# Hybrid transformer stack: attention, retention, feed-forward and gated linear-attention mixers

A Trainium2 kernel in raw Bass, and a series of changes to it. Each change is traced through the code, then its result is given.

Each engine has a `Queue` of recorded steps. A `do` on any queue increments that queue's semaphore, and on `dve`, `act` and `pool` every `do` first waits for the queue's own count, so those three engines finish instructions in recorded order. Weight units are split into a high and a low part and fed to `feature_major` or `token_major` products, which accumulate in eight PSUM banks handed out by `take()`; `bank_free` records each bank's last reader, and `held` marks banks whose contents are still to be read. In a layer, generator steps of the `rv` and `rg` products fill the tensor queue between the `scores`, `turn_probs` and `values` stages of attention. Retention, the output product, the feed-forward and the mixers follow, with `fence()` between phases that reuse the same SBUF bytes.

## The inputs

The reference program's inputs, by name, type and shape:

~~~text
x: float32 [1, 512, 1024]
positions: int32 [512]
norm_gain: float32 [2, 1024]
w_in: float32 [2, 1024, 4096]
w_out: float32 [2, 1024, 1024]
rel_bias: float32 [2, 8, 513]
final_gain: float32 [1024]
norm_ffn1_2: float32 [1, 1024]
ffn1_w_in_2: float32 [1, 1024, 5632]
ffn1_w_out_2: float32 [1, 2816, 1024]
norm_mix_2: float32 [1, 1024]
w_in_2: float32 [1, 1024, 3344]
w_out_2: float32 [1, 1024, 1024]
pool_w_2: float32 [1, 4, 64, 64]
pool_b_2: float32 [1, 256]
pool_scale_2: float32 [1, 256]
hgrn_lb_logits_2: float32 [1, 256]
hgrn_norm_2: float32 [1, 256]
rwkv_mu_2: float32 [1, 1024]
rwkv_w0_2: float32 [1, 256]
rwkv_w2_2: float32 [1, 64, 256]
rwkv_a0_2: float32 [1, 256]
rwkv_a2_2: float32 [1, 64, 256]
rwkv_g2_2: float32 [1, 128, 256]
rwkv_k_k_2: float32 [1, 256]
rwkv_k_a_2: float32 [1, 256]
rwkv_r_k_2: float32 [1, 256]
rwkv_ln_w_2: float32 [1, 256]
rwkv_ln_b_2: float32 [1, 256]
gla_w2_2: float32 [1, 16, 256]
gla_b_2: float32 [1, 256]
gla_norm_2: float32 [1, 256]
norm_ffn2_2: float32 [1, 1024]
ffn2_w_in_2: float32 [1, 1024, 5632]
ffn2_w_out_2: float32 [1, 2816, 1024]
norm_final_2: float32 [1024]
~~~

## The kernel

This version passes the check below. Parts that the changes do not touch are left out, as marked.

~~~python
import math
from contextlib import ExitStack
import concourse.bass as bass
import numpy as np
from concourse import mybir
F32 = mybir.dt.float32
F32R = mybir.dt.float32r
I32 = mybir.dt.int32
ALU = mybir.AluOpType
ACT = mybir.ActivationFunctionType
AX_X = mybir.AxisListType.X
P = 128
SEQ = 512
D = 1024
KT = D // P
TT = SEQ // P
CHUNK = 64
CLIP = 256
ATT_HEADS, ATT_DIM = 8, 64
RET_HEADS, RET_DIM = 4, 128
EPS = 1e-6
GN_EPS = 64e-5
NEG_INF = -1e30
D_FF = 2816
FT = D_FF // P
G = 256
UNIT = 1024
RAW = 4
SPLIT = 3
BANKS = 8
LEVELS = (64, 32, 16, 8, 4, 2, 1)
HALF_E = math.exp(-0.5)
ROUND = 12582912.0
COLS = {}
# ... lines 35 to 39 left out
N_COLS = sum(n for _, n in COLS.values())
SHARED = {"ident": (0, 128), "inv_freq": (128, 64)}
N_SHARED = 192
MIXER = {"same_head": (0, 128), "before": (128, 128), "upto": (256, 128), "pairs": (384, 7 * 128),
         "pairs_ts": (384 + 896, 128), "restart": (1408, 512), "inv_count": (1920, 1024)}
N_MIXER = 1920
class Queue:
    def __init__(self, sem, chained=False):
        self.sem, self.count, self.steps, self.waited = sem, 0, [], {}
        self.chained = chained
    def wait(self, *tokens):
        for token in tokens:
            if token is None:
                continue
            sem, value = token
            if value > self.waited.get(sem, 0):
                self.waited[sem] = value
                self.steps.append(lambda eng, s=sem, v=value: eng.wait_ge(s, v))
    def do(self, emit, *tokens):
        self.wait(*tokens)
        if self.chained:
            self.wait(self.now())
        self.count += 1
        self.steps.append(lambda eng: emit(eng).then_inc(self.sem, 1))
        return (self.sem, self.count)
    def quiet(self, emit, *tokens):
        self.wait(*tokens)
        self.steps.append(emit)
    def dma(self, emit, sem, value, *tokens):
        self.wait(*tokens)
        self.steps.append(lambda eng: emit(eng).then_inc(sem, 16))
        return (sem, value)
    def now(self):
        return (self.sem, self.count) if self.count else None
    def run(self, eng):
        for step in self.steps:
            step(eng)
# ... lines 77 to 86 left out
    def mixer_tiles(*tiles):
        return [t["w_mix_f"][f] for f in tiles]
    def mixer_group(g):
        return [t["w_mix_tok"][g, u] for u in range(4)]
# ... lines 91 to 99 left out
def build(nc, t):
    with ExitStack() as ctx:
        def sbuf(name, shape, dt=F32):
            return ctx.enter_context(nc.sbuf_tensor(f"sb_{name}", shape, dt))
        def sem(name):
            return ctx.enter_context(nc.semaphore(name))
        pe, dve, act, pool, sp = (Queue(sem(f"done_{n}"), n in ("dve", "act", "pool")) for n in ("pe", "dve", "act", "pool", "sp"))
        class Region:
            def __init__(self, at, end):
                self.at, self.end = -(-at // 32) * 32, end
            def room(self, name, *shape, dt=F32):
                names[name] = names.get(name, 0) + 1
                size = -(-int(np.prod(shape)) * 4 // 32) * 32
                assert self.at + size <= self.end, (name, self.at + size, self.end)
                h = nc.alloc_sbuf_tensor_at(f"sb_{name}_{names[name]}", [P, *shape], dt, offset=self.at)
                self.at += size
                return h[(slice(None),) * (1 + len(shape))]
# ... lines 117 to 137 left out
        banks = [ctx.enter_context(nc.psum_tensor(f"bank{i}", [P, 512], F32)) for i in range(BANKS)]
        def col(name, i, rows=slice(0, P)):
            at = COLS[name][0] + i
            return cols[rows, at:at + 1]
# ... lines 142 to 151 left out
        def psum_group(i, out, pairs, *tokens):
            pe.wait(*bank_free[i])
            pe.wait(*tokens)
            for n, (lhsT, rhs) in enumerate(pairs):
                first, last = n == 0, n == len(pairs) - 1
                emit = (lambda e, o=out, l=lhsT, r=rhs, f=first, z=last:
                        e.matmul(o, l, r, start=f, stop=z))
                if last:
                    return pe.do(emit)
                pe.quiet(emit)
# ... lines 162 to 180 left out
        def split_unit():
            n = len(parts)
            src, token = loaded[n]
            width, slot = src.shape[-1], n % SPLIT
            high, low = w_high[:, slot, 0:width], w_low[:, slot, 0:width]
            rounded = copy_act(high, src, token, split_free[slot])
            raw_free[n % RAW] = tt(dve, low, src, high.bitcast(F32), ALU.subtract, rounded)
            parts.append((high, low, raw_free[n % RAW]))
            if len(loaded) < len(order):
                load_unit()
        def split_ahead():
            while len(parts) < min(used[0] + SPLIT, len(order)):
                split_unit()
# ... lines 194 to 201 left out
        def run_products(slot, emits):
            for emit in emits[:-1]:
                pe.quiet(emit)
            split_free[slot] = pe.do(emits[-1])
            return split_free[slot]
        def feature_major(n_units, k_tiles, rhs, *tokens):
            i, k = take(), 0
            pe.wait(*bank_free[i])
            pe.wait(*tokens)
            for _ in range(n_units):
                slot, (high, low, ready) = next_unit()
                pe.wait(ready)
                n_tiles = high.shape[-1] // P
                for j in range(n_tiles):
                    c = slice(j * P, (j + 1) * P)
                    *v, made = rhs(k)
                    pe.wait(made)
                    passes = list(three_passes(banks[i][:, :], (high[:, c], low[:, c]), v, k == 0,
                                               k == k_tiles - 1))
                    k += 1
                    if j < n_tiles - 1:
                        for emit in passes:
                            pe.quiet(emit)
                done = run_products(slot, passes)
            return i, done
        def token_major(pieces):
            out = [take() for _ in range(TT)]
            held.update(out)
            for i in out:
                pe.wait(*bank_free[i])
            pe.wait(xg_made[-1])
            for u in range(KT // 2):
                slot, (high, low, ready) = next_unit()
                pe.wait(ready)
                emits = []
                for j in range(2):
                    k, c = 2 * u + j, slice(j * 512, (j + 1) * 512)
                    for tile, i in enumerate(out):
                        r = slice(tile * P, (tile + 1) * P)
                        emits += three_passes(banks[i][:, :], (xg_high[:, k, r], xg_low[:, k, r]),
                                              (high[:, c], low[:, c]), k == 0, k == KT - 1)
                n = len(emits) // pieces
                for piece in range(pieces - 1):
                    for emit in emits[piece * n:(piece + 1) * n]:
                        pe.quiet(emit)
                    yield
                done = run_products(slot, emits[(pieces - 1) * n:])
                if u < KT // 2 - 1:
                    yield
            token_major_result[:] = [out, done]
        token_major_result = []
        xg_made = [None] * KT
        def xg_tile(k):
            return xg_high[:, k, :], xg_low[:, k, :], xg_made[k]
        def fence():
            ends = [q.now() for q in (pe, dve, act, pool)]
            for q in (dve, act, pool):
                q.wait(*ends)
        def phase():
            fence()
            return Region(phase_at, stay.end)
        def copy_act(out, in_, *tokens, func=ACT.Identity, scale=1.0, bias=0.0, accum=None):
            return act.do(lambda e: e.activation(out, in_, func, bias=bias, scale=scale,
                                                 accum_out=accum), *tokens)
        def tt(q, out, a, b, op, *tokens):
            return q.do(lambda e: e.tensor_tensor(out, a, b, op), *tokens)
        def ts(q, out, a, s1, s2, op0, op1, *tokens):
            return q.do(lambda e: e.tensor_scalar(out, a, s1, s2, op0, op1), *tokens)
        def stt(out, a, s, b, op0, op1, *tokens):
            return dve.do(lambda e: e.scalar_tensor_tensor(out=out, in0=a, scalar=s, in1=b, op0=op0,
                                                           op1=op1), *tokens)
        def recip(out, in_, *tokens):
            return dve.do(lambda e: e.reciprocal(out, in_), *tokens)
        def split_from_bank(high, low, i, *tokens):
            src = banks[i][:, :]
            if len(high.shape) == 3:
                src = src.rearrange("p (f c) -> p f c", c=P)
            rounded = copy_act(high, src, *tokens)
            bank_free[i] = [tt(dve, low, src, high.bitcast(F32), ALU.subtract, rounded)]
            return bank_free[i][0]
        cols_sem, fixed_sem = sem("cols_load"), sem("fixed_loads")
        cols_in = sp.dma(lambda e: e.dma_start(cols, t["cols"]), cols_sem, 16)
        load_unit()
        x_loaded = []
# ... lines 286 to 300 left out
        summed = [None, None]
        def square_in(f, *tokens, adder=pool):
            if f == 0:
                summed[0] = copy_act(square_sum, x[:, f, :], *tokens, summed[1], func=ACT.Square)
            else:
                squared = copy_act(square[:, f % 2, :], x[:, f, :], *tokens, square_free[f % 2],
                                   func=ACT.Square)
                square_free[f % 2] = summed[0] = tt(adder, square_sum, square_sum, square[:, f % 2, :],
                                                    ALU.add, squared, summed[0])
        def finish_norm():
            b = take()
            for tile in range(TT):
                summed[1] = psum_group(b, banks[b][:, tile:tile + 1],
                                       [(square_sum[:, tile * P:(tile + 1) * P], ones[:, 0:1])], summed[0])
            root = copy_act(inv_rms_t, banks[b][:, 0:TT], summed[1], dve.now(), func=ACT.Sqrt,
                            scale=1.0 / D, bias=EPS)
            bank_free[b] = [root]
            side = recip(inv_rms_t, inv_rms_t, root)
            diagonal = square[:, 0, :].rearrange("p (a b) -> p a b", b=P)
            spread = tt(dve, diagonal, ident.unsqueeze(1).to_broadcast([P, TT, P]),
                        inv_rms_t.unsqueeze(2).to_broadcast([P, TT, P]), ALU.mult, *square_free)
            i = take()
            square_free[0] = psum_group(i, banks[i][:, :], [(ones, square[:, 0, :])], spread)
            done = copy_act(inv_rms, banks[i][:, :], square_free[0])
            bank_free[i] = [done]
            return done, side
        def gained(f, gain, *tokens):
            high = copy_act(xg_high[:, f, :], x[:, f, :], *tokens, scale=col(gain, f))
            xg_made[f] = stt(xg_low[:, f, :], x[:, f, :], col(gain, f), xg_high[:, f, :].bitcast(F32),
                             ALU.mult, ALU.subtract, high)
        def norm_of_stream(gain, ready):
            for f in range(KT):
                gained(f, gain, ready(f), pe_used_xg[0])
            sum_squares()
# ... lines 335 to 338 left out
        def normalise(gain, follow, rms_done):
            for f in range(KT):
                follow(f, stt(x[:, f, :], x[:, f, :], col(gain, f), inv_rms, ALU.mult, ALU.mult,
                             rms_done))
        def output_product(n_units, rhs, k_tiles, factor, next_gain, *tokens):
            for f in range(KT):
                i, done = feature_major(n_units, k_tiles, rhs, *tokens)
                added = stt(x[:, f, :], banks[i][:, :], factor, x[:, f, :], ALU.mult, ALU.add, done)
                bank_free[i] = [added]
                if next_gain:
                    gained(f, next_gain, added, pe_used_xg[0])
                square_in(f, added)
        pe_used_xg = [None]
        strip_sem, decay_sem = [sem(f"strips_{i}") for i in range(2)], sem("decays")
        split_unit()
        norm_of_stream("gain0", lambda f: x_loaded[f])
        for q in (pe, dve, act, pool):
            q.wait(fixed_in)
        def rotary_tables(region):
            pos_f = small[:, 0:TT]
            TWO_PI = 2 * math.pi
            part1 = 6.28125
            part2 = round((TWO_PI - part1) * 2 ** 21) / 2 ** 21
            part3 = TWO_PI - part1 - part2
            ready = dve.do(lambda e: e.tensor_copy(pos_f, positions[:, :]))
            angle, turns = region.room("angle", TT, 64), region.room("turns", TT, 64)
            for tile in range(TT):
                made = ts(dve, angle[:, tile, :], shared[:, 128:192], pos_f[:, tile:tile + 1], None,
                          ALU.mult, ALU.bypass, ready)
            made = ts(dve, turns, angle, 1.0 / TWO_PI, ROUND, ALU.mult, ALU.add, made)
            made = ts(dve, turns, turns, ROUND, None, ALU.subtract, ALU.bypass, made)
            for part in (part1, part2, part3):
                made = stt(angle, turns, -part, angle, ALU.mult, ALU.add, made)
            made = ts(dve, angle, angle, math.pi * (1 - 1e-7), -math.pi * (1 - 1e-7), ALU.min, ALU.max, made)
            sin_plus = copy_act(sin2[:, :, 64:128], angle, made, func=ACT.Sin)
            sin_minus = copy_act(sin2[:, :, 0:64], angle, func=ACT.Sin, scale=-1.0)
            absolute = copy_act(turns, angle, made, func=ACT.Abs)
            cos_a = copy_act(cos2[:, :, 0:64], turns, absolute, func=ACT.Sin, scale=-1.0, bias=math.pi / 2)
            rotary = copy_act(cos2[:, :, 64:128], turns, absolute, func=ACT.Sin, scale=-1.0,
                              bias=math.pi / 2)
            return rotary
        rotary = []
        def layer(n, next_gain):
            region = phase()
            tok = {name: region.room(name, TT, 512) for name in ("av", "ag", "rq", "rk", "rv", "rg")}
            att_at = region.at
            att2 = region.room("att", 2, 1280)
            prob = Region(att_at, region.at).room("prob", 4, SEQ)
            rot = region.room("rot", 3, SEQ)
            decays = region.room("decays", RET_HEADS, SEQ)
            y_at = region.at
            qT = region.room("qT", 4, SEQ)
            kT = region.room("kT", 4, SEQ)
            strips = region.room("strips", 4, SEQ)
            probT = region.room("probT", 2, SEQ)
            decays_in = pool.dma(lambda e: e.dma_start(decays, t["decays"]), decay_sem, 16 * (n + 1))
            def load_strips(half, *tokens):
                loaded = pool.dma(lambda e: e.dma_start(strips, t["strips"][n, half]),
                                  strip_sem[half], 16 * (n + 1), *tokens)
                return pool.do(lambda e: e.memset(strips[0:64, :, 448:512], NEG_INF), loaded)
            strips_in = [load_strips(0), None]
            products = [feature_major(1, KT, xg_tile) for _ in range(2)]
            rms_done, side = finish_norm()
            for f in range(8):
                i, done = products[f] if f < 2 else feature_major(1, KT, xg_tile)
                out = qT[:, f, :] if f < 4 else kT[:, f - 4, :]
                qk_done = stt(out, banks[i][:, :], ATT_DIM ** -0.5 if f < 4 else 1.0, inv_rms,
                              ALU.mult, ALU.mult, done, rms_done)
                bank_free[i] = [qk_done]
            landed = {}
            def group_steps(names, pieces):
                for name in names:
                    yield from token_major(pieces)
                    out, done = token_major_result
                    for tile, i in enumerate(out):
                        landed[name] = copy_act(tok[name][:, tile, :], banks[i][:, :], done, side,
                                                func=ACT.Silu if name == "ag" else ACT.Identity,
                                                scale=inv_rms_t[:, tile:tile + 1])
                        bank_free[i] = [landed[name]]
                        held.discard(i)
                        if pieces > 1 and tile < TT - 1:
                            yield
                    pe_used_xg[0] = done
                    yield
            turned, rot_free = {}, [None, None]
            def rotate(name, tile):
                src = tok[name][:, tile, :].rearrange("p (h d) -> p h d", d=P)
                a, b, r = (rot[:, s, :].rearrange("p (h d) -> p h d", d=P) for s in range(3))
                c = cos2[:, tile, :].unsqueeze(1).to_broadcast([P, 4, P])
                s_lo = sin2[:, tile, 0:64].unsqueeze(1).to_broadcast([P, 4, 64])
                s_hi = sin2[:, tile, 64:128].unsqueeze(1).to_broadcast([P, 4, 64])
                tt(dve, a, src, c, ALU.mult, landed[name], rotary[0])
                tt(dve, b[:, :, 0:64], src[:, :, 64:128], s_lo, ALU.mult)
                tt(dve, b[:, :, 64:128], src[:, :, 0:64], s_hi, ALU.mult)
                return tt(dve, r, a, b, ALU.add, rot_free[0])
            def turn_rotated(name, tile, rotated):
                i = take()
                rot_free[0] = transposes(
                    i, [(banks[i][:, h * P:(h + 1) * P], rot[:, 2, h * P:(h + 1) * P])
                        for h in range(4)], rotated)
                turned[name] = copy_act(tok[name][:, tile, :], banks[i][:, :], rot_free[0])
                bank_free[i] = [turned[name]]
            if n == 0:
                rotary.append(rotary_tables(Region(att_at, stay.end)))
            for _ in group_steps(("rq",), 1):
                pass
            for name, before in (("rk", "rq"), ("av", "rk")):
                steps = group_steps((name,), 1)
                for tile in range(TT):
                    rotated = rotate(before, tile)
                    next(steps)
                    turn_rotated(before, tile, rotated)
                for _ in steps:
                    pass
            for _ in group_steps(("ag",), 1):
                pass
            filler = group_steps(("rv", "rg"), 3)
            steps = [(h, q) for h in range(ATT_HEADS) for q in range(TT)]
            state = {}
            def scores(h, q):
                r = slice(64 * (h % 2), 64 * (h % 2) + 64)
                i = take()
                keys = (q + 1) * P
                done = psum_group(i, banks[i][:, 0:keys],
                                  [(qT[r, h // 2, q * P:(q + 1) * P], kT[r, h // 2, 0:keys])], qk_done)
                if (h, q) == (4, 0):
                    strips_in[1] = load_strips(1, state[(3, 3)]["biased"])
                s = state[(h, q)] = {}
                buf = (h * TT + q) % 4
                stat = 8 + 4 * ((h * TT + q) % 4)
                s["p"], s["stat"] = prob[:, buf, 0:keys], stat
                before = state.get(prev(h, q, 4))
                s["biased"] = dve.do(lambda e: e.tensor_tensor_reduce(
                    out=s["p"], in0=banks[i][:, 0:keys], in1=strips[:, h % 4, 512 - keys:512],
                    scale=1.0, scalar=-3e38, op0=ALU.add, op1=ALU.max,
                    accum_out=small[:, stat:stat + 1]), done, strips_in[h // 4],
                    before and before["turned"])
                bank_free[i] = [s["biased"]]
                minus = ts(dve, small[:, stat + 1:stat + 2], small[:, stat:stat + 1], -1.0, None,
                           ALU.mult, ALU.bypass, s["biased"])
                s["exp"] = copy_act(s["p"], s["p"], minus, func=ACT.Exp,
                                    bias=small[:, stat + 1:stat + 2], accum=small[:, stat + 2:stat + 3])
            def prev(h, q, n):
                k = h * TT + q - n
                return (k // TT, k % TT)
            def turn_probs(h, q):
                s = state[(h, q)]
                i = take()
                s["turned"] = transposes(i, [(banks[i][:, k * P:(k + 1) * P],
                                              s["p"][:, k * P:(k + 1) * P]) for k in range(q + 1)],
                                         s["exp"])
                before = state.get(prev(h, q, 2))
                s["buf"] = probT[:, (h * TT + q) % 2, :]
                s["probT"] = copy_act(s["buf"][:, 0:(q + 1) * P], banks[i][:, 0:(q + 1) * P],
                                      s["turned"], before and before["used"])
                bank_free[i] = [s["probT"]]
                s["inv"] = recip(small[:, s["stat"] + 3:s["stat"] + 4],
                                 small[:, s["stat"] + 2:s["stat"] + 3], s["exp"])
            def values(h, q):
                s = state[(h, q)]
                i = take()
                s["used"] = psum_group(i, banks[i][:, 0:ATT_DIM],
                                       [(s["buf"][:, k * P:(k + 1) * P],
                                         tok["av"][:, k, h * ATT_DIM:(h + 1) * ATT_DIM])
                                        for k in range(q + 1)], s["probT"], landed["av"])
                gate = tok["ag"][:, q, h * ATT_DIM:(h + 1) * ATT_DIM]
                s["out"] = stt(gate, banks[i][:, 0:ATT_DIM], small[:, s["stat"] + 3:s["stat"] + 4], gate,
                               ALU.mult, ALU.mult, s["used"], s["inv"], landed["ag"])
                bank_free[i] = [s["out"]]
            for n_step in range(len(steps) + 3):
                if n_step < len(steps):
                    scores(*steps[n_step])
                if n_step:
                    next(filler, None)
                if n_step >= 3:
                    values(*steps[n_step - 3])
                if 2 <= n_step < len(steps) + 2:
                    turn_probs(*steps[n_step - 2])
            for _ in filler:
                pass
            att_out = state[steps[-1]]["out"]
            offs = [0, 512, 896, 1152]
            att_free, weighted = [None, None], {}
            ret_out = None
            def ret_scores(h):
                att = att2[:, h % 2, :]
                for j in range(TT):
                    width = (TT - j) * P
                    i = take()
                    kh = tok["rk"][:, j, h * P:(h + 1) * P]
                    qh = tok["rq"][:, j:TT, h * P:(h + 1) * P]
                    done = psum_group(i, banks[i][:, 0:width].rearrange("p (a b) -> p a b", b=P),
                                      [(kh, qh)], turned["rk"], turned["rq"])
                    weighted[h] = tt(dve, att[:, offs[j]:offs[j] + width], banks[i][:, 0:width],
                                     decays[:, h, 0:width], ALU.mult, done, decays_in, att_free[h % 2])
                    bank_free[i] = [weighted[h]]
            def ret_values(h):
                att = att2[:, h % 2, :]
                i = take()
                held.add(i)
                for q in range(TT):
                    done = psum_group(i, banks[i][:, q * P:(q + 1) * P],
                                      [(att[:, offs[j] + (q - j) * P:offs[j] + (q - j + 1) * P],
                                        tok["rv"][:, j, h * P:(h + 1) * P]) for j in range(q + 1)],
                                      weighted[h], landed["rv"])
                att_free[h % 2] = done
                stat = 32 + 12 * h
                ss, root, inv = (small[:, stat + 4 * k:stat + 4 * k + 4] for k in range(3))
                for q in range(TT):
                    summed = copy_act(rot[:, 0, q * P:(q + 1) * P], banks[i][:, q * P:(q + 1) * P],
                                      done, rot_free[0], func=ACT.Square, accum=ss[:, q:q + 1])
                rooted = copy_act(root, ss, summed, func=ACT.Sqrt, scale=1.0 / RET_DIM, bias=EPS)
                inverted = recip(inv, root, rooted)
                for q in range(TT):
                    normed = copy_act(rot[:, 1, q * P:(q + 1) * P], banks[i][:, q * P:(q + 1) * P], inverted,
                                      rot_free[1], scale=inv[:, q:q + 1])
                bank_free[i] = [normed]
                held.discard(i)
                gate = tok["rg"][:, :, h * P:(h + 1) * P]
                rot_free[1] = tt(pool, gate, gate, rot[:, 1, :].rearrange("p (a b) -> p a b", b=P),
                                 ALU.mult, normed, gated)
                return rot_free[1]
            over = Region(y_at, stay.end)
            y_high, y_low = (over.room(part, KT, SEQ, dt=F32R) for part in ("y_high", "y_low"))
            def turn_output(half, name, tile, made):
                i = take()
                done = transposes(i, [(banks[i][:, f * P:(f + 1) * P],
                                       tok[name][:, tile, f * P:(f + 1) * P]) for f in range(4)], made)
                part = (slice(None), slice(4 * half, 4 * half + 4), slice(tile * P, (tile + 1) * P))
                return split_from_bank(y_high[part], y_low[part], i, done)
            gated = copy_act(tok["rg"].rearrange("p a b -> p (a b)"), tok["rg"].rearrange("p a b -> p (a b)"),
                             landed["rg"], func=ACT.Silu)
            for h in range(RET_HEADS + 1):
                if h < RET_HEADS:
                    ret_scores(h)
                    att_turned = turn_output(0, "ag", h, att_out)
                if h:
                    ret_out = ret_values(h - 1)
            for tile in range(TT):
                ret_turned = turn_output(1, "rg", tile, ret_out)
            output_product(1, lambda k: (y_high[:, k, :], y_low[:, k, :],
                                         att_turned if k < 4 else ret_turned), KT, 1.0, next_gain)
        layer(0, "gain1")
        layer(1, None)
# ... lines 583 to 585 left out
        def feed_forward(which, next_gain):
            region = phase()
            h_high, h_low = (region.room(part, FT, SEQ, dt=F32R) for part in ("h_high", "h_low"))
            gate = region.room("gate", 2, SEQ)
            up = region.room("up", 2, SEQ)
            h_made = []
            for f in range(FT):
# ... lines 593 to 595 left out
                if f == 0:
                    rms_done, _ = finish_norm()
                gated = tt(dve, gate[:, b, :], banks[ig][:, :], inv_rms, ALU.mult, gate_done, rms_done)
                bank_free[ig] = [gated]
                silu = copy_act(gate[:, b, :], gate[:, b, :], gated, func=ACT.Silu)
                upped = tt(dve, up[:, b, :], banks[iu][:, :], inv_rms, ALU.mult, up_done)
                bank_free[iu] = [upped]
                product = tt(dve, up[:, b, :], gate[:, b, :], up[:, b, :], ALU.mult, silu, upped)
                rounded = copy_act(h_high[:, f, :], up[:, b, :], product)
                h_made.append(tt(dve, h_low[:, f, :], up[:, b, :], h_high[:, f, :].bitcast(F32),
# ... lines 606 to 608 left out
        def over_tiles(ap, n=TT):
            return ap.unsqueeze(1).to_broadcast([P, n, ap.shape[-1]])
        def mixers():
# ... lines 612 to 626 left out
            def table(name):
                at, n = MIXER[name]
                return mixer[:, at:at + n]
# ... lines 630 to 643 left out
            def projected():
                return early.pop(0) if early else feature_major(1, KT, xg_tile)
# ... lines 646 to 667 left out
            def pool_outputs():
                for f in range(2):
                    for r in (slice(0, 64), slice(64, 128)):
                        i = take()
                        done = psum_group(i, banks[i][r, :], [(pool_w[r, f, :], window[r, f, :])], pooled)
                        bank_free[i] = [ts(dve, y_pool[r, f, :], banks[i][r, :], col("pool_b", f, r),
                                           col("pool_scale", f, r), ALU.add, ALU.mult, done)]
# ... lines 675 to 679 left out
            def head_tile(h):
                return slice(64 * (h % 2), 64 * (h % 2) + 64), h // 2
# ... lines 682 to 687 left out
            def pairs(m):
                n = LEVELS.index(m)
                return table("pairs")[:, n * P:(n + 1) * P]
            def pair_mask(m):
                v = halves(pairs(m), m, True)
                return v.unsqueeze(1).to_broadcast([P, TT, v.shape[1], m])
# ... lines 694 to 730 left out
                def scores(n):
                    m, e = levels[n], E2[n % 2]
                    for h in range(4):
                        r, g = head_tile(h)
                        i = take()
                        if m <= 64:
                            for tile in range(TT):
                                et = e[r, g, tile * P:(tile + 1) * P]
                                out = banks[i][:, tile * 64:(tile + 1) * 64]
                                done = psum_group(i, out.rearrange("p (n c) -> p n c", c=m),
                                                  [(et, halves(et, m, True))], *factors[n])
                            data = banks[i][:, 0:256].rearrange("p (t n c) -> p t n c", t=TT, c=m)
                            out = halves(near[:, h, :], m, True, "p (t n c) -> p t n c")
                            bank_free[i] = [dve.do(lambda e, o=out, d=data, m=m: e.copy_predicated(
                                o, pair_mask(m).bitcast(I32), d), done)]
                        elif m == 128:
                            for n_far, key in enumerate((0, 2)):
                                done = psum_group(i, banks[i][:, n_far * P:(n_far + 1) * P],
                                                  [(e[r, g, key * P:(key + 1) * P],
                                                    e[r, g, (key + 1) * P:(key + 2) * P])], *factors[n])
                            bank_free[i] = [copy_act(far[:, h, 0:256], banks[i][:, 0:256], done)]
                        else:
                            for key in range(2):
                                done = psum_group(i, banks[i][:, key * 256:(key + 1) * 256],
                                                  [(e[r, g, key * P:(key + 1) * P], e[r, g, 256:512])],
                                                  *factors[n])
                            bank_free[i] = [copy_act(far[:, h, 256:768], banks[i][:, :], done)]
                    e_free[n % 2] = done
# ... lines 759 to 804 left out
            def value_steps(name, func):
                yield from token_major(1)
                out, done = token_major_result
                v2 = operands[name][3]
                for tile, i in enumerate(out):
                    s = inv_rms_t[:, tile:tile + 1]
                    copy_act(v2[:, tile, 0:G], banks[i][:, 0:G], done, norms[1], scale=s)
                    v_done[name] = copy_act(v2[:, tile, G:], banks[i][:, G:], func=func, scale=s)
                    bank_free[i] = [v_done[name]]
                    held.discard(i)
                yield
# ... lines 816 to 845 left out
            def gla_steps():
                q2, k2, c2, _ = operands["gla"]
                for f in range(2):
                    i, done = projected()
                    bank_free[i] = [stt(q2[:, f, :], banks[i][:, :], 0.125, inv_rms, ALU.mult, ALU.mult,
                                        done)]
                    yield
                    i, done = projected()
                    bank_free[i] = [tt(dve, k2[:, f, :], banks[i][:, :], inv_rms, ALU.mult, done)]
                    yield
                i, done = projected()
                ga = ga_sb[0:16, :]
                ga_done = tt(dve, ga, banks[i][0:16, :], inv_rms[0:16, :], ALU.mult, done)
                bank_free[i] = [ga_done]
                for f in range(2):
                    size = operands["gla"][3][:, f, :]
                    i = take()
                    done = psum_group(i, banks[i][:, :], [(gla_w2[0:16, f * P:(f + 1) * P], ga)], ga_done)
                    low = ts(dve, c2[:, f, :], banks[i][:, :], col("gla_b", f), 0.0, ALU.add, ALU.min, done)
                    sized = copy_act(size, banks[i][:, :], low, func=ACT.Abs, bias=col("gla_b", f))
                    bank_free[i] = [sized]
                    copy_act(size, size, func=ACT.Exp, scale=-1.0)
                    logs = copy_act(size, size, func=ACT.Ln, bias=1.0)
                    tt(dve, c2[:, f, :], c2[:, f, :], size, ALU.subtract, logs)
                    ts(dve, c2[:, f, :], c2[:, f, :], 1.0 / 16, None, ALU.mult, ALU.bypass)
                yield
            values_h, others = value_steps("hgrn", ACT.Sigmoid), gla_steps()
            values_g = value_steps("gla", ACT.Silu)
            def fill_hgrn(n):
                if n == 0:
                    next(values_h)
                    next(values_h)
                    pool_outputs()
                elif n != 7:
                    next(values_h if n < 3 else others if n < 9 else values_g)
            finish_hgrn = linear_attention("hgrn", y_tok["hgrn"], fill_hgrn)
            region = Region(first_at, second_at)
            mixed = region.room("mixed", 8, SEQ)
            shifted = region.room("shifted", 2, SEQ)
            keep = small[:, 100:108]
            kept = ts(dve, keep, cols[:, COLS["rwkv_mu"][0]:COLS["rwkv_mu"][0] + 8], -1.0, 1.0, ALU.mult,
                      ALU.add)
            mix = [None]
            def rwkv_steps():
                for f in range(8):
                    i, done = projected()
                    s = shifted[:, f % 2, :]
                    scaled = tt(dve, s, banks[i][:, :], inv_rms, ALU.mult, done, act.now())
                    bank_free[i] = [scaled]
                    own = copy_act(mixed[:, f, :], s, scaled, kept, scale=keep[:, f:f + 1])
                    mix[0] = stt(mixed[:, f, 1:], s[:, 0:SEQ - 1], col("rwkv_mu", f), mixed[:, f, 1:],
                                 ALU.mult, ALU.add, own)
                    yield
            projections = rwkv_steps()
            free_xg = Region(xg_at, phase_at)
# ... lines 901 to 909 left out
            g_tok = Region(stay.end - kept_bytes, stay.end).room("g_tok", TT, G)
            rr, rk, rv = mixed[:, 0:2, :], mixed[:, 2:4, :], mixed[:, 4:6, :]
            prepared = {}
            def operand_steps():
# ... lines 914 to 1016 left out
            XT, AT, X = (region.room(n, 4, TT * P) for n in ("XT", "AT", "X"))
# ... lines 1018 to 1039 left out
            def tile_of(ap):
                return lambda tile: ap[:, tile * P:(tile + 1) * P]
            cols64 = lambda b, tile: b[:, tile * 64:(tile + 1) * 64]
            HEADS = range(4)
# ... lines 1044 to 1168 left out
            U = kkE.rearrange("p a b -> p (a b)").rearrange("p (a b) -> p a b", b=G)
# ... lines 1170 to 1301 left out
def constants():
# ... lines 1303 to 1314 left out
    def put(name, a):
        at, n = MIXER[name]
        mixer[:, at:at + n] = a.reshape(a.shape[0], n)
    put("same_head", (r // 64 == c // 64).astype(f32))
    put("before", ((r // 64 == c // 64) & (r < c)).astype(f32))
# ... lines 1320 to 1327 left out
    put("inv_count", (1.0 / count).astype(f32))
    return shared, decays, mixer
def layouts(inputs):
    a = {k: np.asarray(v) for k, v in inputs.items()}
    def tiles(w, m=P):
        k, n = w.shape
        return w.reshape(k // P, P, n // m, m).transpose(2, 1, 0, 3).reshape(n // m, P, -1)
    def groups(w):
        k, n = w.shape
        return w.reshape(k // 256, 2, P, n // 512, 512).transpose(3, 0, 2, 1, 4).reshape(
            n // 512, k // 256, P, 1024)
    out = {"xT": a["x"][0].T.reshape(KT, P, SEQ).transpose(1, 0, 2),
           "positions": a["positions"].astype(np.int32).reshape(TT, P).T}
    w_in = a["w_in"]
    out["w_qk"] = np.stack([tiles(w[:, 0:1024]) for w in w_in])
    order = (4, 5, 2, 3, 6, 7)
    out["w_tok"] = np.stack([np.concatenate([groups(w[:, 512 * g:512 * g + 512]) for g in order])
                             for w in w_in])
    out["w_out"] = np.stack([tiles(w) for w in a["w_out"]])
    r = a["rel_bias"]
    distance = np.arange(P)[:, None] + (SEQ - P) - np.arange(SEQ)[None, :]
    strips = r[:, :, np.clip(distance, -CLIP, CLIP) + CLIP]
    out["strips"] = strips.reshape(2, 2, 4, P, SEQ).transpose(0, 1, 3, 2, 4)
    ffn = [(a["ffn1_w_in_2"][0], a["ffn1_w_out_2"][0]), (a["ffn2_w_in_2"][0], a["ffn2_w_out_2"][0])]
    out["w_ffn_in"] = np.stack([np.stack([tiles(w[:, :D_FF]), tiles(w[:, D_FF:])], 1)
                                .reshape(2 * FT, P, UNIT) for w, _ in ffn])
    out["w_ffn_out"] = np.stack([tiles(w) for _, w in ffn])
    named = {"gain0": a["norm_gain"][0], "gain1": a["norm_gain"][1], "final_gain": a["final_gain"],
             "norm_ffn1": a["norm_ffn1_2"], "norm_mix": a["norm_mix_2"], "norm_ffn2": a["norm_ffn2_2"],
             "norm_final": a["norm_final_2"], "pool_b": a["pool_b_2"], "pool_scale": a["pool_scale_2"],
             "rwkv_mu": a["rwkv_mu_2"], "rwkv_w0": a["rwkv_w0_2"], "rwkv_a0": a["rwkv_a0_2"],
             "rwkv_k_k": a["rwkv_k_k_2"], "rwkv_k_a": a["rwkv_k_a_2"], "rwkv_r_k": a["rwkv_r_k_2"],
             "gla_b": a["gla_b_2"], "lb_logits": a["hgrn_lb_logits_2"]}
    out["cols"] = np.concatenate([named[k].reshape(n, P).T for k, (_, n) in COLS.items()], axis=1)
    out["shared"], out["decays"], out["mixer"] = constants()
    w = a["w_in_2"][0]
    feature_cols = ((0, 256), (1280, 2304), (256, 512), (512, 768), (2304, 2560), (2560, 2816))
# ... lines 1365 to 1368 left out
    out["w_mix_out"] = tiles(np.concatenate([w[0:512], w[768:1024]]))
    out["w_mix_out_rwkv"] = tiles(w[512:768], 512).reshape(2, P, 2, 4, P).transpose(
        0, 1, 3, 2, 4).reshape(2, P, UNIT)
    out["rows"] = np.stack([np.broadcast_to(a[k][0], (P, G)) for k in
                            ("hgrn_norm_2", "rwkv_ln_w_2", "rwkv_ln_b_2", "gla_norm_2")], axis=1)
    out["lora"] = np.stack([np.concatenate([a["rwkv_w2_2"][0], a["rwkv_a2_2"][0]]), a["rwkv_g2_2"][0]], 1)
    out["gla_w2"] = a["gla_w2_2"][0]
    out["pool_w"] = a["pool_w_2"][0].reshape(2, P, 64).transpose(1, 0, 2)
    out["inv_count"] = out["mixer"][:, N_MIXER:].reshape(P, 2, SEQ)
    out["mixer"] = out["mixer"][:, :N_MIXER]
    return {k: np.ascontiguousarray(v) for k, v in out.items()}
def kernel(**inputs):
# ... lines 1381 to 1384 left out
    t = {k: nc.dram_tensor(k, v.shape, mybir.dt.from_np(v.dtype), kind="ExternalInput").ap()
         for k, v in arrays.items()}
    t["outT"] = nc.dram_tensor("outT", (P, KT, SEQ), F32, kind="ExternalOutput").ap()
# ... lines 1388 to 1391 left out
~~~

## The check

Each version is built for the chip and then run in the instruction-level simulator with its race detector on. The run must end, and the outputs must be finite and agree with the reference within bounds. A version can fail by a data race (a PSUM bank conflict among them), a semaphore race, a deadlock, NaN or inf, wrong values, a read of memory that it has not written, or a refusal by the build. The simulator fills memory that was never written with NaN and refuses most reads of bytes that still belong to an earlier tile.

## Change 1, to the kernel above

~~~diff
--- before.py
+++ after.py
@@ -452,7 +452,7 @@
                     pass
             for _ in group_steps(("ag",), 1):
                 pass
-            filler = group_steps(("rv", "rg"), 3)
+            filler = group_steps(("rv", "rg"), 4)
             steps = [(h, q) for h in range(ATT_HEADS) for q in range(TT)]
             state = {}
             def scores(h, q):
@@ -508,8 +508,7 @@
             for n_step in range(len(steps) + 3):
                 if n_step < len(steps):
                     scores(*steps[n_step])
-                if n_step:
-                    next(filler, None)
+                next(filler, None)
                 if n_step >= 3:
                     values(*steps[n_step - 3])
                 if 2 <= n_step < len(steps) + 2:
~~~

The change cuts each weight unit of the `rv` and `rg` products into four pieces instead of three, and advances `filler` from the first attention step on. Two things are to be checked: whether `take()` gives `scores`, `turn_probs` and `values` only banks outside those held by `token_major`, and whether `filler` steps left after the loop land `rg` before `gated` reads it.

`token_major` runs `held.update(out)` in the step that takes its four banks, and `group_steps` reaches `held.discard(i)` only after `bank_free[i] = [landed[name]]`. `scores`, `turn_probs` and `values` record `bank_free[i]` before they return, and no `filler` step runs inside them. At step 0 the bank of `scores` therefore already carries its `biased` token when `token_major` starts. Four held banks of `BANKS = 8` leave four for attention. The Trainium skill's PSUM page confines the clear of a starting matmul to the bank it writes, so interleaved attention matmuls leave the open sums intact.

With four pieces `token_major` yields 3 times in each of 4 units and 3 times between units, 15 in all. Advance 16 lands tile 0 and three more land the rest: 19 per group, 38 for both. The final slice `emits[(pieces - 1) * n:]` issues every remaining pass. The loop advances 35 times, so tiles 1 to 3 of `rg` fall to `for _ in filler:`, which stands before `gated`. `gated` waits for the fourth copy, and the chained act queue has finished the other three.

Verdict: it passes the check.

Result: the version passed the check.

## Change 2, to the kernel above

This one passes the check and is taken as given; a later change starts from it.

~~~diff
--- before.py
+++ after.py
@@ -872,12 +872,9 @@
             values_h, others = value_steps("hgrn", ACT.Sigmoid), gla_steps()
             values_g = value_steps("gla", ACT.Silu)
             def fill_hgrn(n):
+                next(values_h if n < 4 else others if n < 9 else values_g)
                 if n == 0:
-                    next(values_h)
-                    next(values_h)
                     pool_outputs()
-                elif n != 7:
-                    next(values_h if n < 3 else others if n < 9 else values_g)
             finish_hgrn = linear_attention("hgrn", y_tok["hgrn"], fill_hgrn)
             region = Region(first_at, second_at)
             mixed = region.room("mixed", 8, SEQ)
~~~

## Change 3, on top of change 2

~~~diff
--- before.py
+++ after.py
@@ -248,6 +248,7 @@
                 done = run_products(slot, emits[(pieces - 1) * n:])
                 if u < KT // 2 - 1:
                     yield
+            held.difference_update(out)
             token_major_result[:] = [out, done]
         token_major_result = []
         xg_made = [None] * KT
@@ -415,7 +416,6 @@
                                                 func=ACT.Silu if name == "ag" else ACT.Identity,
                                                 scale=inv_rms_t[:, tile:tile + 1])
                         bank_free[i] = [landed[name]]
-                        held.discard(i)
                         if pieces > 1 and tile < TT - 1:
                             yield
                     pe_used_xg[0] = done
~~~

The change moves the release of the four product banks from `held` out of `group_steps`, where it followed each copy, to the end of `token_major`. Two things are to be checked: whether every bank of `out` stays out of reach of `take()` until its `copy_act` and `bank_free` are recorded, across the yields for `rv` and `rg`, and whether `held.discard(i)` in `value_steps` removes no later holder's bank.

For `rv` and `rg`, `filler` uses three pieces: `token_major` yields 11 times, and a group's advance 12 issues the last products, empties `held` of `out`, copies tile 0 and yields. Tiles 1, 2 and 3 of `rv` are copied at loop steps 13, 14 and 15, those of `rg` at 28, 29 and 30. Between the first copy and the last stand nine `take()` calls: three each of `values`, `turn_probs` and `scores`. All eight banks are open to them, three still holding uncopied products. For such a bank `bank_free[i]` holds the token that `token_major` already waited for, so `Queue.wait` adds no wait, and the first matmul, with `start=f` true, overwrites the product in the columns it writes.

The copy then reads attention data. It follows an `exp` on the chained act queue, which waits through `minus` and `biased` for the newest `scores` matmul; matmuls complete in program order by the Trainium skill's PSUM page. Every access is thus ordered, and `tok["rv"]` and `tok["rg"]` receive wrong numbers.

In `value_steps` nothing yields between the end of `token_major` and the copies, so its `held.discard(i)` finds nothing to remove.

Verdict: it gives wrong values.

Result: the version gave wrong values.

~~~text
output 0 (1, 512, 1024): relative error 6.030e-01 (under 2e-2 is asked for); farthest at (0, 479, 273): 5.291977882385254 for -0.31381115317344666
~~~

## Change 4, to the kernel above

~~~diff
--- before.py
+++ after.py
@@ -349,7 +349,7 @@
                     gained(f, next_gain, added, pe_used_xg[0])
                 square_in(f, added)
         pe_used_xg = [None]
-        strip_sem, decay_sem = [sem(f"strips_{i}") for i in range(2)], sem("decays")
+        strip_sem, decay_sem = [sem(f"strip_{i}") for i in range(4)], sem("decays")
         split_unit()
         norm_of_stream("gain0", lambda f: x_loaded[f])
         for q in (pe, dve, act, pool):
@@ -392,11 +392,13 @@
             strips = region.room("strips", 4, SEQ)
             probT = region.room("probT", 2, SEQ)
             decays_in = pool.dma(lambda e: e.dma_start(decays, t["decays"]), decay_sem, 16 * (n + 1))
-            def load_strips(half, *tokens):
-                loaded = pool.dma(lambda e: e.dma_start(strips, t["strips"][n, half]),
-                                  strip_sem[half], 16 * (n + 1), *tokens)
-                return pool.do(lambda e: e.memset(strips[0:64, :, 448:512], NEG_INF), loaded)
-            strips_in = [load_strips(0), None]
+            def load_strip(h, *tokens):
+                loaded = pool.dma(lambda e: e.dma_start(strips[:, h % 4, :], t["strips"][n, h]),
+                                  strip_sem[h % 4], 16 * (2 * n + h // 4 + 1), *tokens)
+                strips_in[h] = pool.do(lambda e: e.memset(strips[0:64, h % 4, 448:512], NEG_INF), loaded)
+            strips_in = {}
+            for h in range(4):
+                load_strip(h)
             products = [feature_major(1, KT, xg_tile) for _ in range(2)]
             rms_done, side = finish_norm()
             for f in range(8):
@@ -411,13 +413,15 @@
                     yield from token_major(pieces)
                     out, done = token_major_result
                     for tile, i in enumerate(out):
-                        landed[name] = copy_act(tok[name][:, tile, :], banks[i][:, :], done, side,
-                                                func=ACT.Silu if name == "ag" else ACT.Identity,
-                                                scale=inv_rms_t[:, tile:tile + 1])
+                        if name in ("rv", "rg"):
+                            landed[name] = ts(dve, tok[name][:, tile, :], banks[i][:, :],
+                                              inv_rms_t[:, tile:tile + 1], None, ALU.mult, ALU.bypass, done)
+                        else:
+                            landed[name] = copy_act(tok[name][:, tile, :], banks[i][:, :], done, side,
+                                                    func=ACT.Silu if name == "ag" else ACT.Identity,
+                                                    scale=inv_rms_t[:, tile:tile + 1])
                         bank_free[i] = [landed[name]]
                         held.discard(i)
-                        if pieces > 1 and tile < TT - 1:
-                            yield
                     pe_used_xg[0] = done
                     yield
             turned, rot_free = {}, [None, None]
@@ -452,7 +456,7 @@
                     pass
             for _ in group_steps(("ag",), 1):
                 pass
-            filler = group_steps(("rv", "rg"), 3)
+            filler = group_steps(("rv", "rg"), 4)
             steps = [(h, q) for h in range(ATT_HEADS) for q in range(TT)]
             state = {}
             def scores(h, q):
@@ -461,8 +465,8 @@
                 keys = (q + 1) * P
                 done = psum_group(i, banks[i][:, 0:keys],
                                   [(qT[r, h // 2, q * P:(q + 1) * P], kT[r, h // 2, 0:keys])], qk_done)
-                if (h, q) == (4, 0):
-                    strips_in[1] = load_strips(1, state[(3, 3)]["biased"])
+                if q == 0 and 1 <= h <= 4:
+                    load_strip(h + 3, state[(h - 1, TT - 1)]["biased"])
                 s = state[(h, q)] = {}
                 buf = (h * TT + q) % 4
                 stat = 8 + 4 * ((h * TT + q) % 4)
@@ -471,7 +475,7 @@
                 s["biased"] = dve.do(lambda e: e.tensor_tensor_reduce(
                     out=s["p"], in0=banks[i][:, 0:keys], in1=strips[:, h % 4, 512 - keys:512],
                     scale=1.0, scalar=-3e38, op0=ALU.add, op1=ALU.max,
-                    accum_out=small[:, stat:stat + 1]), done, strips_in[h // 4],
+                    accum_out=small[:, stat:stat + 1]), done, strips_in[h],
                     before and before["turned"])
                 bank_free[i] = [s["biased"]]
                 minus = ts(dve, small[:, stat + 1:stat + 2], small[:, stat:stat + 1], -1.0, None,
@@ -1347,7 +1351,7 @@
     r = a["rel_bias"]
     distance = np.arange(P)[:, None] + (SEQ - P) - np.arange(SEQ)[None, :]
     strips = r[:, :, np.clip(distance, -CLIP, CLIP) + CLIP]
-    out["strips"] = strips.reshape(2, 2, 4, P, SEQ).transpose(0, 1, 3, 2, 4)
+    out["strips"] = strips
     ffn = [(a["ffn1_w_in_2"][0], a["ffn1_w_out_2"][0]), (a["ffn2_w_in_2"][0], a["ffn2_w_out_2"][0])]
     out["w_ffn_in"] = np.stack([np.stack([tiles(w[:, :D_FF]), tiles(w[:, D_FF:])], 1)
                                 .reshape(2 * FT, P, UNIT) for w, _ in ffn])
~~~

The change loads `strips` per head through four semaphores, lands `rv` and `rg` with `ts` on the vector engine, and regroups the `filler` steps. Two things are to be checked: whether each `load_strip` overwrites its slot only after that slot's last `biased` read, with `strip_sem` values matching the count of loads, and whether `ts` reads `inv_rms_t` after `side` without naming that token.

Slot `h % 4` is loaded twice per layer, for heads `h` and `h + 4`. On its semaphore the targets `16 * (2 * n + h // 4 + 1)` are 16 and 32 in layer 0, then 48 and 64 in layer 1, one increment of 16 per load. The memset waits for the full count, which by the Trainium skill's DMA page means all data has landed, and only afterwards does the pool queue issue the slot's next load. At `(h, 0)`, for `h` from 1 to 4, `load_strip(h + 3, ...)` refills slot `h - 1` after `biased` of `(h - 1, 3)`. `dve` is chained, so all four reads of that head are finished. The first four loads of layer 1 follow `phase()`, whose `fence()` makes the pool queue wait for the `dve` count that covers the last `biased` of layer 0. Each head waits on its own `strips_in[h]`, and the untransposed array supplies `[128, 512]` at `[n, h]`.

`side` is the `recip` into `inv_rms_t`, an earlier instruction on `dve`. The `ts` instructions are on the same chained queue, so they start after it has completed without naming it. `gated` on `act` names `landed["rg"]`, now the fourth `ts`, which covers all four. Each group needs 16 advances, 32 together, within the loop's 34.

Verdict: it passes the check.

Result: the version passed the check.

## Change 5, on top of change 4

~~~diff
--- before.py
+++ after.py
@@ -554,14 +554,12 @@
                 rooted = copy_act(root, ss, summed, func=ACT.Sqrt, scale=1.0 / RET_DIM, bias=EPS)
                 inverted = recip(inv, root, rooted)
                 for q in range(TT):
-                    normed = copy_act(rot[:, 1, q * P:(q + 1) * P], banks[i][:, q * P:(q + 1) * P], inverted,
-                                      rot_free[1], scale=inv[:, q:q + 1])
-                bank_free[i] = [normed]
+                    gate = tok["rg"][:, q, h * P:(h + 1) * P]
+                    out = stt(gate, banks[i][:, q * P:(q + 1) * P], inv[:, q:q + 1], gate, ALU.mult,
+                              ALU.mult, inverted, landed["rg"])
+                bank_free[i] = [out]
                 held.discard(i)
-                gate = tok["rg"][:, :, h * P:(h + 1) * P]
-                rot_free[1] = tt(pool, gate, gate, rot[:, 1, :].rearrange("p (a b) -> p a b", b=P),
-                                 ALU.mult, normed, gated)
-                return rot_free[1]
+                return out
             over = Region(y_at, stay.end)
             y_high, y_low = (over.room(part, KT, SEQ, dt=F32R) for part in ("y_high", "y_low"))
             def turn_output(half, name, tile, made):
@@ -570,8 +568,6 @@
                                        tok[name][:, tile, f * P:(f + 1) * P]) for f in range(4)], made)
                 part = (slice(None), slice(4 * half, 4 * half + 4), slice(tile * P, (tile + 1) * P))
                 return split_from_bank(y_high[part], y_low[part], i, done)
-            gated = copy_act(tok["rg"].rearrange("p a b -> p (a b)"), tok["rg"].rearrange("p a b -> p (a b)"),
-                             landed["rg"], func=ACT.Silu)
             for h in range(RET_HEADS + 1):
                 if h < RET_HEADS:
                     ret_scores(h)
~~~

The change makes `ret_values` multiply the bank, `inv` and `tok["rg"]` in one `stt` per tile, and removes the `gated` activation over `tok["rg"]`. Two things are to be checked: whether `tok["rg"]` holds the gate with `Silu` applied when `stt` reads it, and whether the waits on `inverted` and `landed["rg"]` and the returned `out` order every access to `tok["rg"]`.

`tok["rg"]` is landed in `group_steps` by `ts(dve, ...)` with `ALU.mult` by `inv_rms_t` and `ALU.bypass`, a pure scaling. `func=ACT.Silu if name == "ag" else ACT.Identity` sits in the `else` branch, which `rg` never enters, and would pick `Silu` only for `ag`. In the version it starts from, `gated` was the one instruction that applied `Silu` to `rg`. With it removed, `stt` multiplies bank, `inv` and the raw gate g. The intended factor is g times sigmoid(g), so every retention element lacks the factor sigmoid(g), which is 0.5 at g = 0.

The ordering holds. `landed["rg"]` is a `dve` token, the four `ts` and sixteen `stt` share the chained `dve` queue, and the transposes receive `ret_out`, the last of them. So the wrong numbers are read in good order: `turn_output(1, "rg", tile, ret_out)` puts them into tiles 4 to 7 of `y_high` and `y_low`, and `output_product` adds their product with the output weights into `x` in both layers. The output leaves its bounds.

Verdict: it gives wrong values.

Result: the version gave wrong values.

~~~text
output 0 (1, 512, 1024): relative error 6.643e-01 (under 2e-2 is asked for); farthest at (0, 255, 443): 3.310680866241455 for -0.3244211673736572
~~~
